# A change to a kernel

A Trainium2 kernel in Tile for eight cores. Each change is traced through the code before it is run; then its result is given, and at the end why.

## The inputs

From the reference program:

~~~python
D_MODEL = 1024
BATCH = 1
SEQ = 2048
DEPTH = 1
D_RNN = D_MODEL
RNN_BLOCKS = 16
RNN_BLOCK = D_RNN // RNN_BLOCKS
CONV_WIDTH = 4
LRU_C = 8.0
N_HEADS = 8
HEAD_DIM = D_MODEL // (2 * N_HEADS)
V_DIM = 2 * HEAD_DIM
D_QK = N_HEADS * 2 * HEAD_DIM
D_ATTN = N_HEADS * V_DIM
Q_BLOCK = 128
SPLIT_SIZES = (D_RNN, D_RNN, D_QK, D_QK, D_ATTN, D_ATTN, 2 * D_MODEL)
D_IN_TOTAL = sum(SPLIT_SIZES)
NORM_EPS = 1e-6
kernel_name = "hawk_diffattn_gated_parallel_block"
_first_inputs = setup_float32
_narrow_inputs = setup_float32
~~~

The reference program's inputs, by name, type and shape, before any split over the cores:

~~~text
x: bfloat16 [1, 2048, 1024]
pre_g: bfloat16 [1, 1024]
post_g: bfloat16 [1, 1024]
w_in: bfloat16 [1, 1024, 8192]
conv_w: bfloat16 [1, 4, 1024]
conv_b: bfloat16 [1, 1024]
lru_wa: bfloat16 [1, 16, 64, 64]
lru_ba: bfloat16 [1, 16, 64]
lru_wx: bfloat16 [1, 16, 64, 64]
lru_bx: bfloat16 [1, 16, 64]
lru_a: bfloat16 [1, 1024]
attn_lq1: bfloat16 [1, 64]
attn_lk1: bfloat16 [1, 64]
attn_lq2: bfloat16 [1, 64]
attn_lk2: bfloat16 [1, 64]
subln_g: bfloat16 [1, 128]
w_br_rnn: bfloat16 [1, 1024, 1024]
w_br_attn: bfloat16 [1, 1024, 1024]
w_out: bfloat16 [1, 1024, 1024]
~~~

## The kernel

This version passes the check below.

~~~python
import concourse.bass as bass
import concourse.tile as tile
from concourse import mybir
from concourse.kernels.custom_comms.mesh import (
    tile_mesh_allgather_device,
    tile_mesh_alltoall_device,
)
ALL = ("core_a", "core_b", "hbm")
F32 = mybir.dt.float32
BF = mybir.dt.bfloat16
ACT = mybir.ActivationFunctionType
ALU = mybir.AluOpType
AX = mybir.AxisListType
GROUPS = [list(range(8))]
EPS = 1e-6
LAM_INIT = 0.2
BOUND = 64.0
THR = (BOUND * 8.0) ** 2
def input_shard_spec():
    return {
        "conv_w": (None, None, ALL),
        "conv_b": (None, ALL),
        "lru_wa": (None, ALL, None, None),
        "lru_wx": (None, ALL, None, None),
        "lru_ba": (None, ALL, None),
        "lru_bx": (None, ALL, None),
        "lru_a": (None, ALL),
    }
def kernel(tc, ins, outs):
    nc = tc.nc
    out = outs[0]
    pid = nc.sync.partition_id()
    V, S, G, T = nc.vector, nc.scalar, nc.gpsimd, nc.tensor
    from contextlib import ExitStack
    with ExitStack() as st:
        cst = st.enter_context(tc.tile_pool(name="cst", bufs=1))
        big = st.enter_context(tc.tile_pool(name="big", bufs=1))
        ov = st.enter_context(tc.tile_pool(name="ov", bufs=1))
        wk = st.enter_context(tc.tile_pool(name="wk", bufs=2))
        sm = st.enter_context(tc.tile_pool(name="sm", bufs=4))
        pp = st.enter_context(tc.tile_pool(name="pp", bufs=2, space=bass.MemoryType.PSUM))
        ps_s = st.enter_context(tc.tile_pool(name="pss", bufs=2, space=bass.MemoryType.PSUM))
        ps_o = st.enter_context(tc.tile_pool(name="pso", bufs=2, space=bass.MemoryType.PSUM))
        ET = mybir.EngineType
        man = ExitStack()
        man.enter_context(tc.manual_schedule(engines={ET.PE, ET.SP, ET.Pool}))
        ug = [[ov.tile([128, 8, 4, 128], BF, name=f"ug{p}{h}", offset=p * 16384 + h * 8192) for h in range(2)] for p in range(2)]
        wgm = ov.tile([128, 8, 2048], BF, name="wgm", offset=32768)
        wA = ov.tile([128, 8, 6, 128], BF, name="wA", offset=81920)
        xo = big.tile([128, 2, 1024], BF, name="xo")
        for p in range(2):
            nc.sync.dma_start(out=xo[:, p, :], in_=ins["x"][0, bass.ds(pid * 128 + p * 1024, 128), :])
        wv = ins["w_in"].rearrange("o (t p) f -> p (o t) f", p=128)
        def load_wA(part):
            return nc.sync.dma_start(out=wA[:, :, part, :], in_=wv[:, :, bass.ds(pid * 128 + part * 1024, 128)])
        def load_wgm(c):
            return nc.sync.dma_start(out=wgm[:, :, c * 512:(c + 1) * 512], in_=wv[:, :, 6144 + c * 512:6144 + (c + 1) * 512])
        load_wA(2)
        load_wA(3)
        load_wgm(0)
        prm = cst.tile([32, 128], BF, name="prm")
        V.memset(prm[:], 0.0)
        S.dma_start(out=prm[0:8, :], in_=ins["pre_g"][0].rearrange("(t p) -> t p", p=128))
        S.dma_start(out=prm[8:12, :], in_=ins["conv_w"][0])
        S.dma_start(out=prm[12:13, :], in_=ins["conv_b"][:, :])
        S.dma_start(out=prm[13:14, :], in_=ins["lru_ba"][0].rearrange("g j -> (g j)").unsqueeze(0))
        G.dma_start(out=prm[14:15, :], in_=ins["lru_bx"][0].rearrange("g j -> (g j)").unsqueeze(0))
        G.dma_start(out=prm[15:16, :], in_=ins["lru_a"][:, :])
        G.dma_start(out=prm[16:17, :], in_=ins["subln_g"][:, :])
        ident = cst.tile([128, 128], BF, name="ident")
        G.memset(ident[:], 1.0)
        G.affine_select(out=ident[:], in_=ident[:], pattern=[[-1, 128]], compare_op=ALU.is_equal, fill=0.0, base=0, channel_multiplier=1)
        mhalf = cst.tile([128, 8], F32, name="mhalf")
        G.memset(mhalf[:], -0.5)
        def rsqrt(dst, src, n):
            G.tensor_tensor(dst, src, mhalf[:, 0:n], ALU.pow)
        qz = big.tile([128, 2, 2048], BF, name="qz")
        kz = big.tile([128, 2, 2048], BF, name="kz")
        lo, hi = slice(0, 64), slice(64, 128)
        V.memset(kz[hi, 0, :], 0.0)
        V.memset(kz[lo, 1, :], 0.0)
        uo = big.tile([128, 2, 8, 128], BF, name="uo")
        prmf = cst.tile([128, 32], F32, name="prmf")
        uns = []
        for p in range(2):
            sq = wk.tile([128, 1024], BF, tag="sq", name="sq", bufs=1)
            ss = sm.tile([128, 1], F32, tag="ss", name="ss")
            S.activation(sq[:], xo[:, p, :], ACT.Square, accum_out=ss[:])
            ms = sm.tile([128, 1], F32, tag="ms", name="ms")
            V.tensor_scalar(ms[:], ss[:], 1.0 / 1024, EPS, ALU.mult, ALU.add)
            rs = sm.tile([128, 1], F32, tag="rs", name="rs")
            rsqrt(rs[:], ms[:], 1)
            un = wk.tile([128, 1024], BF, tag="un", name="un")
            V.tensor_scalar(un[:], xo[:, p, :], rs[:], None, ALU.mult)
            uns.append(un)
        late = []
        with tc.collective(replica_groups=GROUPS, shared_outs=[ug[p][h][:] for p in range(2) for h in range(2)], sems=4, stream="u") as cc:
            incs = []
            for p in range(2):
                for h in range(2):
                    pt = ps_s.tile([128, 4, 128], BF, tag="s", name="pt")
                    for t in range(4):
                        T.transpose(pt[:, t, :], uns[p][:, (h * 4 + t) * 128:(h * 4 + t + 1) * 128], ident[:])
                    if p == 0 and h == 0:
                        ppr = pp.tile([128, 32], BF, tag="p", name="ppr")
                        T.transpose(ppr[:], prm[:], ident[0:32, 0:32])
                        V.tensor_copy(prmf[:], ppr[:])
                    V.tensor_tensor(uo[:, p, h * 4:h * 4 + 4, :], pt[:], prmf[:, h * 4:h * 4 + 4].unsqueeze(2).to_broadcast([128, 4, 128]), ALU.mult)
                    k = p * 2 + h
                    incs.append(cc.remote_dma_broadcast_einops(
                        ug[p][h][:].rearrange("p r t k -> p r (t k)"), uo[:, p, h * 4:h * 4 + 4, :].rearrange("p t k -> p (t k)"),
                        remote_sem=cc.sems[k], repeat="R p f -> S p R f"))
            trig = cc.last_trigger.ins.name
            for k in range(4):
                cc.wait_inc(cc.sems[k], incs[k], acquire=[ug[k // 2][k % 2][:]])
        for f, arg in ((load_wA, 0), (load_wA, 4), (load_wA, 5), (load_wA, 1), (load_wgm, 1), (load_wgm, 2), (load_wgm, 3)):
            ld = f(arg)
            if not late:
                tc.add_manual_dep(ld.ins, trig, mybir.DependencyInfo(mybir.DependencyClass.Sync, mybir.DependencyReason.DATA), reason="loads after the sends")
            late.append(ld)
        wg = cst.tile([128, 2, 128], BF, name="wg")
        V.memset(wg[:], 0.0)
        for i, n in enumerate(("lru_wa", "lru_wx")):
            for g in range(2):
                nc.sync.dma_start(out=wg[g * 64:(g + 1) * 64, i, g * 64:(g + 1) * 64], in_=ins[n][0, g])
        lam_in = cst.tile([128, 4, 64], BF, name="lam_in")
        for i, n in enumerate(("attn_lq1", "attn_lk1", "attn_lq2", "attn_lk2")):
            nc.sync.dma_start(out=lam_in[:, i, :], in_=ins[n][0, :].partition_broadcast(128))
        post_b = cst.tile([128, 1024], BF, name="post_b")
        nc.sync.dma_start(out=post_b[:], in_=ins["post_g"][0, :].partition_broadcast(128))
        G.memset(qz[hi, 0, :], 0.0)
        G.memset(qz[lo, 1, :], 0.0)
        for r in (64, 96):
            V.memset(kz[r:r + 1, 0, :], 1.0)
            V.memset(kz[r - 64:r - 63, 1, :], 1.0)
        bones = cst.tile([128, 128], BF, name="bones")
        G.memset(bones[:], 0.0)
        G.memset(bones[0:64, 0:64], 1.0)
        G.memset(bones[64:128, 64:128], 1.0)
        onec = cst.tile([128, 1], BF, name="onec")
        G.memset(onec[:], 1.0)
        xr = big.tile([128, 3 + 2048], BF, name="xr")
        G.memset(xr[:, 0:3], 0.0)
        va = big.tile([128, 16, 129], BF, name="va")
        G.memset(va[:, :, 128:129], 1.0)
        hb = cst.tile([128, 2], F32, name="hb")
        V.tensor_scalar(hb[:], prmf[:, 13:15], 0.5, None, ALU.mult)
        cwf = prmf[:, 8:12]
        ab = cst.tile([128, 4], F32, name="ab")
        S.activation(ab[:, 0:1], prmf[:, 15:16], ACT.Abs)
        S.activation(ab[:, 0:1], ab[:, 0:1], ACT.Exp, scale=-1.0)
        S.activation(ab[:, 0:1], ab[:, 0:1], ACT.Ln, bias=1.0)
        V.tensor_scalar(ab[:, 1:2], prmf[:, 15:16], -1.0, 0.0, ALU.mult, ALU.max)
        V.tensor_tensor(ab[:, 2:3], ab[:, 0:1], ab[:, 1:2], ALU.add)
        sp4 = cst.tile([128, 2], F32, name="sp4")
        V.tensor_scalar(sp4[:, 0:1], ab[:, 2:3], 4.0, None, ALU.mult)
        V.tensor_scalar(sp4[:, 1:2], ab[:, 2:3], -4.0, None, ALU.mult)
        subf = cst.tile([128, 1], F32, name="subf")
        V.tensor_scalar(subf[:], prmf[:, 16:17], (1.0 - LAM_INIT) * 0.5, None, ALU.mult)
        gt = big.tile([128, 2, 8, 256], BF, name="gt")
        def gm_unit(u):
            ps = pp.tile([128, 2, 256], F32, tag="p", name="ps")
            for j in range(2):
                col = (u * 2 + j) * 128
                for t in range(8):
                    T.matmul(ps[:, j, :], wgm[:, t, col:col + 128], uo[:, :, t, :], start=t == 0, stop=t == 7)
                if j == 0:
                    yield
            tg = wk.tile([128, 2, 256], BF, tag="tg", name="tg", bufs=1)
            S.activation(tg[:], ps[:], ACT.Tanh, scale=0.5)
            d = (u % 4) * 2
            V.tensor_scalar(gt[:, u // 4, d:d + 2, :], tg[:], 0.5, 0.5, ALU.mult, ALU.add)
            yield
        for u in range(2):
            for _ in gm_unit(u):
                pass
        def mm(ps, part, c, ts):
            for t in ts:
                T.matmul(ps, wA[:, t, part, :], ug[c // 2][t // 4][:, (c % 2) * 4:(c % 2) * 4 + 4, t % 4, :], start=t == 0, stop=t == 7)
        nmx = cst.tile([128, 2, 4], F32, name="nmx")
        def qk_mm(tiles, p, h):
            for cc_ in range(2):
                for n in range(2):
                    mm(tiles[cc_][:, n, :], 2 + n, p * 2 + cc_, range(h * 4, h * 4 + 4))
        def qk_evac(tiles, p):
            res = []
            for cc_ in range(2):
                c = p * 2 + cc_
                tk = slice(c * 512, (c + 1) * 512)
                for n, z in ((0, qz), (1, kz)):
                    ps = tiles[cc_][:, n, :]
                    V.tensor_copy(z[lo, 0, tk], ps[lo, :])
                    if n == 0:
                        V.tensor_copy(z[hi, 1, tk], ps[hi, :])
                    else:
                        S.copy(z[hi, 1, tk], ps[hi, :])
                    sqn = wk.tile([128, 512], BF, tag="sqn", name="sqn", bufs=4)
                    S.activation(sqn[:], ps, ACT.Square)
                    res.append((n, c, sqn))
            return res
        def qk_norm(res):
            for n, c, sqn in res:
                pn = ps_o.tile([128, 512], F32, tag="o", name="pn")
                T.matmul(pn[:], bones[:], sqn[:], start=True, stop=True)
                V.reduce_max(nmx[:, n, c:c + 1], pn[:], axis=AX.X)
        t0 = [ps_s.tile([128, 2, 512], F32, tag="s", name="pqk") for _ in range(2)]
        qk_mm(t0, 0, 0)
        qk_mm(t0, 0, 1)
        r0 = qk_evac(t0, 0)
        t1 = [ps_s.tile([128, 2, 512], F32, tag="s", name="pqk") for _ in range(2)]
        qk_mm(t1, 1, 0)
        qk_norm(r0)
        qk_mm(t1, 1, 1)
        r1 = qk_evac(t1, 1)
        sza = big.tile([128, 16, 128], BF, name="sza")
        def vza(u):
            ps = pp.tile([128, 2, 256], F32, tag="p", name="ps")
            for j in range(2):
                ti = u * 2 + j
                for t in range(8):
                    T.matmul(ps[:, j, :], ug[ti // 8][t // 4][:, ti % 8, t % 4, :], wA[:, t, 4:6, :], start=t == 0, stop=t == 7)
            ti = u * 2
            V.tensor_copy(va[:, ti:ti + 2, 0:128], ps[:, :, 0:128])
            tz = wk.tile([128, 2, 128], F32, tag="tz", name="tz")
            S.activation(tz[:], ps[:, :, 128:256], ACT.Tanh, scale=0.5)
            V.scalar_tensor_tensor(sza[:, ti:ti + 2, :], tz[:], 1.0, ps[:, :, 128:256], ALU.add, ALU.mult)
        yrs = big.tile([128, 8, 2, 128], BF, name="yrs")
        a = ov.tile([128, 2048], F32, name="a", offset=65536)
        m2 = ov.tile([128, 2048], F32, name="m2", offset=73728)
        bb = ov.tile([128, 2048], F32, name="bb", offset=94208)
        def xr_proj(c):
            ps = pp.tile([128, 512], F32, tag="p", name="ps")
            mm(ps[:], 0, c, range(8))
            V.tensor_copy(xr[:, 3 + c * 512:3 + (c + 1) * 512], ps[:])
            xc = wk.tile([128, 512], F32, tag="xc", name="xc", bufs=1)
            V.tensor_scalar(xc[:], xr[:, c * 512:c * 512 + 512], cwf[:, 0:1], prmf[:, 12:13], ALU.mult, ALU.add)
            for k in range(1, 3):
                V.scalar_tensor_tensor(xc[:], xr[:, c * 512 + k:c * 512 + k + 512], cwf[:, k:k + 1], xc[:], ALU.mult, ALU.add)
            xb = wk.tile([128, 512], BF, tag="xb", name="xb")
            V.scalar_tensor_tensor(xb[:], xr[:, c * 512 + 3:c * 512 + 515], cwf[:, 3:4], xc[:], ALU.mult, ALU.add)
            return xb
        def lru_in(c, xb):
            tk = slice(c * 512, (c + 1) * 512)
            pr = pp.tile([128, 512], F32, tag="p", name="pr")
            T.matmul(pr[:], wg[:, 0, :], xb[:], start=True, stop=True)
            tr = wk.tile([128, 512], F32, tag="tr", name="tr")
            S.activation(tr[:], pr[:], ACT.Tanh, bias=hb[:, 0:1], scale=0.5)
            pi = pp.tile([128, 512], F32, tag="p", name="pi")
            T.matmul(pi[:], wg[:, 1, :], xb[:], start=True, stop=True)
            ti_ = wk.tile([128, 512], F32, tag="ti", name="ti_", bufs=1)
            S.activation(ti_[:], pi[:], ACT.Tanh, bias=hb[:, 1:2], scale=0.5)
            S.activation(a[:, tk], tr[:], ACT.Exp, bias=sp4[:, 1:2], scale=sp4[:, 1:2])
            th = wk.tile([128, 512], F32, tag="th", name="th", bufs=1)
            S.activation(th[:], tr[:], ACT.Tanh, bias=sp4[:, 0:1], scale=sp4[:, 0:1])
            V.tensor_tensor(tr[:], a[:, tk], a[:, tk], ALU.mult)
            V.scalar_tensor_tensor(m2[:, tk], tr[:], 1.0, th[:], ALU.add, ALU.mult)
            V.scalar_tensor_tensor(bb[:, tk], ti_[:], 1.0, xb[:], ALU.add, ALU.mult)
        xbs = {}
        for step in ("x0", "x1", "n", "v0", "l0", "v1", "x2", "l1", "v2", "x3", "l2", "v3", "v4", "l3", "v5", "v6", "v7"):
            k = step[1:]
            if step == "n":
                qk_norm(r1)
                nm2 = cst.tile([128, 4], F32, name="nm2")
                V.tensor_reduce(nm2[:, 0:2], nmx[:], AX.X, ALU.max)
                V.tensor_tensor(nm2[:, 2:3], nm2[:, 0:1], nm2[:, 1:2], ALU.mult)
                okb = cst.tile([128, 1], BF, name="okb")
                V.tensor_scalar(okb[:], nm2[:, 2:3], THR, None, ALU.is_le)
            elif step[0] == "x":
                xbs[k] = xr_proj(int(k))
            elif step[0] == "l":
                lru_in(int(k), xbs[k])
                if k == "0":
                    pk = ps_o.tile([1, 1], F32, tag="o", name="pk")
                    T.matmul(pk[:], okb[:], onec[:], start=True, stop=True)
                    oki = cst.tile([1, 1], mybir.dt.int32, name="oki")
                    V.tensor_copy(oki[:], pk[:])
            else:
                vza(int(k))
        lam_t = cst.tile([128, 64], F32, name="lam_t")
        lam_s = cst.tile([128, 4], F32, name="lam_s")
        for i in range(2):
            V.scalar_tensor_tensor(lam_t[:], lam_in[:, 2 * i, :], 1.0, lam_in[:, 2 * i + 1, :], ALU.mult, ALU.mult, accum_out=lam_s[:, i:i + 1])
        S.activation(lam_s[:, 0:2], lam_s[:, 0:2], ACT.Exp)
        V.tensor_tensor(lam_s[:, 2:3], lam_s[:, 0:1], lam_s[:, 1:2], ALU.subtract)
        lam = cst.tile([128, 1], F32, name="lam")
        V.tensor_scalar(lam[:], lam_s[:, 2:3], LAM_INIT, None, ALU.add)
        man.close()
        nok = nc.values_load(oki[0:1, 0:1], min_val=0, max_val=128)
        with tc.If(nok < 128, preferred_fallthrough_block=False):
            nmz = big.tile([128, 2, 128], BF, name="nmz")
            V.memset(nmz[:], 0.0)
            for i in range(16):
                qs = slice(i * 128, (i + 1) * 128)
                nk = (i + 1) * 128
                nch = (nk + 511) // 512
                mx = sm.tile([128, 2, 4], F32, tag="mx", name="mx")
                for c in range(2):
                    for ch in range(nch):
                        w = min(512, nk - ch * 512)
                        ps = pp.tile([128, 512], F32, tag="p", name="ps")
                        last = ch == nch - 1
                        T.matmul(ps[:, 0:w], qz[:, c, qs], kz[:, c, ch * 512:ch * 512 + w], start=True, stop=True)
                        if last:
                            dm = wk.tile([128, 128], F32, tag="dm", name="dm")
                            V.tensor_copy(dm[:], ps[:, w - 128:w])
                            G.affine_select(out=dm[:], in_=dm[:], pattern=[[-1, 128]], compare_op=ALU.is_ge, fill=-3e38, base=0, channel_multiplier=1)
                            V.reduce_max(mx[:, c, ch:ch + 1], dm[:], axis=AX.X)
                            if w > 128:
                                m1 = sm.tile([128, 1], F32, tag="m1", name="m1")
                                V.reduce_max(m1[:], ps[:, 0:w - 128], axis=AX.X)
                                V.tensor_tensor(mx[:, c, ch:ch + 1], mx[:, c, ch:ch + 1], m1[:], ALU.max)
                        else:
                            V.reduce_max(mx[:, c, ch:ch + 1], ps[:], axis=AX.X)
                nf = sm.tile([128, 2], F32, tag="nf", name="nf")
                V.tensor_reduce(nf[:], mx[:, :, 0:nch], AX.X, ALU.max, negate=True)
                for c in range(2):
                    r = 64 - 64 * c
                    V.tensor_copy(nmz[:, c, r:r + 1], nf[:, c:c + 1])
                    V.tensor_tensor(nmz[:, c, r + 32:r + 33], nf[:, c:c + 1], nmz[:, c, r:r + 1], ALU.subtract)
                    pm = ps_o.tile([128, 128], BF, tag="o", name="pm")
                    T.transpose(pm[:], nmz[:, c, :], ident[:])
                    for rr in (r, r + 32):
                        V.tensor_copy(qz[rr:rr + 1, c, qs], pm[rr:rr + 1, :])
        man2 = ExitStack()
        man2.enter_context(tc.manual_schedule(engines={ET.PE, ET.SP}))
        W = {}
        def rnn_out():
            S.activation(m2[:], m2[:], ACT.Sqrt)
            h = m2
            for c in range(4):
                tk = slice(c * 512, (c + 1) * 512)
                V.scalar_tensor_tensor(bb[:, tk], bb[:, tk], 0.5, m2[:, tk], ALU.mult, ALU.mult)
                V.tensor_tensor_scan(h[:, tk], a[:, tk], bb[:, tk], 0.0 if c == 0 else h[:, c * 512 - 1:c * 512], ALU.mult, ALU.add)
                ps = pp.tile([128, 512], F32, tag="p", name="ps")
                mm(ps[:], 1, c, range(4))
                yield
                mm(ps[:], 1, c, range(4, 8))
                tz2 = wk.tile([128, 512], F32, tag="tz2", name="tz2", bufs=1)
                S.activation(tz2[:], ps[:], ACT.Tanh, scale=0.5)
                V.scalar_tensor_tensor(tz2[:], tz2[:], 1.0, ps[:], ALU.add, ALU.mult)
                s0 = (c % 2) * 4
                V.scalar_tensor_tensor(
                    yrs[:, s0:s0 + 4, c // 2, :], h[:, tk].rearrange("p (s k) -> p s k", s=4), 0.5,
                    tz2[:].rearrange("p (s k) -> p s k", s=4), ALU.mult, ALU.mult)
                yield
            W["yrv"] = ov.tile([128, 8, 2, 128], BF, name="yrv", offset=90112)
            tile_mesh_alltoall_device(
                tc, W["yrv"][:].rearrange("p r a k -> p r (a k)"), yrs[:].rearrange("p r a k -> p r (a k)"), replica_groups=GROUPS, stream="r")
            for n, o, s in (("wbr", 0, "w_br_rnn"), ("wba", 16384, "w_br_attn"), ("wo", 65536, "w_out")):
                W[n] = ov.tile([128, 8, 1024], BF, name=n, offset=o)
                nc.sync.dma_start(out=W[n][:], in_=ins[s].rearrange("o (t p) f -> p (o t) f", p=128))
        def gms():
            for u in range(2, 8):
                yield from gm_unit(u)
        def br_r():
            trg = W["trg"] = ov.tile([128, 8, 256], BF, name="trg", offset=81920)
            for d2 in range(4):
                ps = pp.tile([128, 2, 256], F32, tag="p", name="ps")
                for j in range(2):
                    dt = d2 * 2 + j
                    for e in range(8):
                        T.matmul(ps[:, j, :], W["wbr"][:, e, dt * 128:(dt + 1) * 128], W["yrv"][:, e, :, :], start=e == 0, stop=e == 7)
                    if j == 0:
                        yield
                V.tensor_tensor(trg[:, d2 * 2:d2 * 2 + 2, :], ps[:], gt[:, 0, d2 * 2:d2 * 2 + 2, :], ALU.mult)
                yield
        yas = [big.tile([128, 8, 128], BF, name=f"yas{p}") for p in range(2)]
        yav = [big.tile([128, 8, 128], BF, name=f"yav{p}") for p in range(2)]
        def tail(p):
            pk_ = slice(p * 128, (p + 1) * 128)
            mT = ov.tile([128, 8, 128], BF, name=f"mT{p}", offset=86016 + p * 2048)
            for d4 in range(2):
                ps = pp.tile([128, 4, 128], F32, tag="p", name="ps")
                for j in range(4):
                    dt = d4 * 4 + j
                    for e in range(8):
                        T.matmul(ps[:, j, :], W["wba"][:, e, dt * 128:(dt + 1) * 128], yav[p][:, e, :], start=e == 0, stop=e == 7)
                    if j == 1:
                        yield
                tm = wk.tile([128, 4, 128], F32, tag="tm", name="tm", bufs=1)
                V.tensor_tensor(tm[:], ps[:], gt[:, 1, d4 * 4:d4 * 4 + 4, pk_], ALU.mult)
                V.tensor_tensor(mT[:, d4 * 4:d4 * 4 + 4, :], tm[:], W["trg"][:, d4 * 4:d4 * 4 + 4, pk_], ALU.add)
                yield
            yy = wk.tile([128, 2, 512], F32, tag="yy", name="yy", bufs=1)
            s2 = sm.tile([128, 2], F32, tag="s2", name="s2")
            ysq = wk.tile([128, 512], BF, tag="sq", name="ysq", bufs=1)
            for n in range(2):
                ps = pp.tile([128, 512], F32, tag="p", name="ps")
                for dt in range(8):
                    T.matmul(ps[:], mT[:, dt, :], W["wo"][:, dt, n * 512:(n + 1) * 512], start=dt == 0, stop=dt == 7)
                    if dt == 3:
                        yield
                S.activation(ysq[:], ps[:], ACT.Square, accum_out=s2[:, n:n + 1])
                V.tensor_tensor(yy[:, n, :], ps[:], post_b[:, n * 512:(n + 1) * 512], ALU.mult)
                if n == 0:
                    yield
            ss = sm.tile([128, 1], F32, tag="ss", name="ss")
            V.tensor_tensor(ss[:], s2[:, 0:1], s2[:, 1:2], ALU.add)
            ms = sm.tile([128, 1], F32, tag="ms", name="ms")
            V.tensor_scalar(ms[:], ss[:], 1.0 / 1024, EPS, ALU.mult, ALU.add)
            rs = sm.tile([128, 1], F32, tag="rs", name="rs")
            rsqrt(rs[:], ms[:], 1)
            ot = wk.tile([128, 1024], BF, tag="un", name="ot")
            V.scalar_tensor_tensor(ot[:], yy[:].rearrange("p n f -> p (n f)"), rs[:], xo[:, p, :], ALU.mult, ALU.add)
            og = ov.tile([128, 8, 1024], BF, name=f"og{p}", offset=32768 + p * 16384)
            tile_mesh_allgather_device(tc, og[:], ot[:], "R p f -> S p R f", replica_groups=GROUPS, stream=f"o{p}")
            nc.sync.dma_start(
                out=out[0, p * 1024:(p + 1) * 1024, :].rearrange("(r k) f -> k r f", r=8), in_=og[:]
            )
            yield
        batches = [(i, j0, min(4, i + 1 - j0)) for i in range(16) for j0 in range(0, i + 1, 4)]
        pts, pos = {}, {}
        def emit_S(b):
            i, j0, n = batches[b]
            qs = slice(i * 128, (i + 1) * 128)
            ps = ps_s.tile([128, 4, 2, 128], F32, tag="s", name="ps")
            for jj in range(n):
                j = j0 + jj
                for c in range(2):
                    T.matmul(ps[:, jj, c, :], kz[:, c, j * 128:(j + 1) * 128], qz[:, c, qs], start=True, stop=True)
            pt = wk.tile([128, 4, 2, 128], BF, tag="pt", name="pt", bufs=3)
            S.activation(pt[:, 0:n], ps[:, 0:n], ACT.Exp, scale=0.125)
            if j0 + n == i + 1:
                G.affine_select(out=pt[:, n - 1], in_=pt[:, n - 1], pattern=[[0, 2], [1, 128]], compare_op=ALU.is_ge, fill=0.0, base=0, channel_multiplier=-1)
            pts[b] = pt
        def emit_AV(b):
            i, j0, n = batches[b]
            if j0 == 0:
                pos[i] = ps_o.tile([128, 2, 256], F32, tag="o", name="po")
            po, pt = pos[i], pts.pop(b)
            for jj in range(n):
                j = j0 + jj
                for c in range(2):
                    T.matmul(po[:, c, 0:129], pt[:, jj, c, :], va[:, j, :], start=j == 0 and c == 0, stop=j == i, skip_group_check=True)
            if j0 + n < i + 1:
                return None
            ri = sm.tile([128, 2], F32, tag="ri", name="ri")
            V.reciprocal(ri[:], po[:, :, 128])
            l2 = sm.tile([128, 1], F32, tag="l2", name="l2")
            V.tensor_tensor(l2[:], ri[:, 1:2], lam[:], ALU.mult)
            t2 = wk.tile([128, 128], F32, tag="t2", name="t2")
            V.tensor_scalar(t2[:], po[:, 1, 0:128], l2[:], None, ALU.mult)
            o = wk.tile([128, 128], F32, tag="o", name="o")
            V.scalar_tensor_tensor(o[:], po[:, 0, 0:128], ri[:, 0:1], t2[:], ALU.mult, ALU.subtract)
            osq = wk.tile([128, 128], F32, tag="osq", name="osq")
            ss = sm.tile([128, 1], F32, tag="ss", name="ss")
            V.scalar_tensor_tensor(osq[:], o[:], 1.0, o[:], ALU.mult, ALU.mult, accum_out=ss[:])
            ms = sm.tile([128, 1], F32, tag="ms", name="ms")
            V.tensor_scalar(ms[:], ss[:], 1.0 / 128, EPS, ALU.mult, ALU.add)
            rs = sm.tile([128, 1], F32, tag="rs", name="rs")
            rsqrt(rs[:], ms[:], 1)
            ya = wk.tile([128, 128], BF, tag="ya", name="ya", bufs=3)
            V.scalar_tensor_tensor(ya[:], o[:], rs[:], sza[:, i, :], ALU.mult, ALU.mult)
            return ya
        def emit_T(i, ya):
            pm = pp.tile([128, 128], BF, tag="p", name="pm")
            T.transpose(pm[:], ya[:], ident[:])
            V.tensor_scalar(yas[i // 8][:, i % 8, :], pm[:], subf[:], None, ALU.mult)
            if i % 8 == 7:
                tile_mesh_alltoall_device(tc, yav[i // 8][:], yas[i // 8][:], replica_groups=GROUPS, stream=f"a{i // 8}")
        def chain():
            yield from rnn_out()
            yield from gms()
            yield from br_r()
        fill = chain()
        quota, done, total = 0.0, 0, 28
        pend = []
        emit_S(0)
        for b in range(len(batches)):
            if b + 1 < len(batches):
                emit_S(b + 1)
            quota += 1.0 if b < 12 else 16.0 / 28
            while done < min(total, int(quota + 1e-6)):
                next(fill, None)
                done += 1
            ya = emit_AV(b)
            pend = [(d - 1, i, y) for d, i, y in pend]
            while pend and pend[0][0] <= 0:
                emit_T(*pend.pop(0)[1:])
            if ya is not None:
                pend.append((2, batches[b][0], ya))
        for _ in fill:
            pass
        t0_ = tail(0)
        next(t0_)
        next(t0_)
        next(t0_)
        for _, i, y in pend:
            emit_T(i, y)
        for _ in t0_:
            pass
        for _ in tail(1):
            pass
        man2.close()
~~~

## The check

Each version is built for the chip and then run in the instruction-level simulator with its race detector on. The run must end, and the outputs must be finite and agree with the reference within bounds. A version can fail by a data race, a semaphore race, a deadlock, NaN or inf, wrong values, a read of memory that it has not written, or a refusal by the build. The simulator fills memory that was never written with NaN and refuses most reads of bytes that still belong to an earlier tile. Tile gives a tile its slot at its first write; tiles of one tag take their slots in the order in which the code first writes them, while other ready work may be reordered; a deadlock over slots is found when the kernel is built.

## Change 1, to the kernel above

~~~diff
--- before.py
+++ after.py
@@ -1,10 +1,8 @@
 import concourse.bass as bass
 import concourse.tile as tile
 from concourse import mybir
-from concourse.kernels.custom_comms.mesh import (
-    tile_mesh_allgather_device,
-    tile_mesh_alltoall_device,
-)
+from concourse.kernels.custom_comms.mesh import tile_mesh_alltoall_device
+from concourse.replica_groups import get_cc_xor_peer_info
 ALL = ("core_a", "core_b", "hbm")
 F32 = mybir.dt.float32
 BF = mybir.dt.bfloat16
@@ -54,10 +52,11 @@
         def load_wA(part):
             return nc.sync.dma_start(out=wA[:, :, part, :], in_=wv[:, :, bass.ds(pid * 128 + part * 1024, 128)])
         def load_wgm(c):
-            return nc.sync.dma_start(out=wgm[:, :, c * 512:(c + 1) * 512], in_=wv[:, :, 6144 + c * 512:6144 + (c + 1) * 512])
+            c0, c1 = c
+            return nc.sync.dma_start(out=wgm[:, :, c0:c1], in_=wv[:, :, 6144 + c0:6144 + c1])
+        load_wgm((0, 256))
         load_wA(2)
         load_wA(3)
-        load_wgm(0)
         prm = cst.tile([32, 128], BF, name="prm")
         V.memset(prm[:], 0.0)
         S.dma_start(out=prm[0:8, :], in_=ins["pre_g"][0].rearrange("(t p) -> t p", p=128))
@@ -113,7 +112,7 @@
             trig = cc.last_trigger.ins.name
             for k in range(4):
                 cc.wait_inc(cc.sems[k], incs[k], acquire=[ug[k // 2][k % 2][:]])
-        for f, arg in ((load_wA, 0), (load_wA, 4), (load_wA, 5), (load_wA, 1), (load_wgm, 1), (load_wgm, 2), (load_wgm, 3)):
+        for f, arg in ((load_wA, 4), (load_wA, 5), (load_wA, 0), (load_wA, 1), (load_wgm, (256, 1024)), (load_wgm, (1024, 2048))):
             ld = f(arg)
             if not late:
                 tc.add_manual_dep(ld.ins, trig, mybir.DependencyInfo(mybir.DependencyClass.Sync, mybir.DependencyReason.DATA), reason="loads after the sends")
@@ -130,9 +129,6 @@
         nc.sync.dma_start(out=post_b[:], in_=ins["post_g"][0, :].partition_broadcast(128))
         G.memset(qz[hi, 0, :], 0.0)
         G.memset(qz[lo, 1, :], 0.0)
-        for r in (64, 96):
-            V.memset(kz[r:r + 1, 0, :], 1.0)
-            V.memset(kz[r - 64:r - 63, 1, :], 1.0)
         bones = cst.tile([128, 128], BF, name="bones")
         G.memset(bones[:], 0.0)
         G.memset(bones[0:64, 0:64], 1.0)
@@ -143,6 +139,11 @@
         G.memset(xr[:, 0:3], 0.0)
         va = big.tile([128, 16, 129], BF, name="va")
         G.memset(va[:, :, 128:129], 1.0)
+        half = cst.tile([128, 1], F32, name="half")
+        G.memset(half[:], 0.5)
+        for r in (64, 96):
+            G.memset(kz[r:r + 1, 0, :], 1.0)
+            G.memset(kz[r - 64:r - 63, 1, :], 1.0)
         hb = cst.tile([128, 2], F32, name="hb")
         V.tensor_scalar(hb[:], prmf[:, 13:15], 0.5, None, ALU.mult)
         cwf = prmf[:, 8:12]
@@ -171,9 +172,8 @@
             d = (u % 4) * 2
             V.tensor_scalar(gt[:, u // 4, d:d + 2, :], tg[:], 0.5, 0.5, ALU.mult, ALU.add)
             yield
-        for u in range(2):
-            for _ in gm_unit(u):
-                pass
+        for _ in gm_unit(0):
+            pass
         def mm(ps, part, c, ts):
             for t in ts:
                 T.matmul(ps, wA[:, t, part, :], ug[c // 2][t // 4][:, (c % 2) * 4:(c % 2) * 4 + 4, t % 4, :], start=t == 0, stop=t == 7)
@@ -228,54 +228,22 @@
         a = ov.tile([128, 2048], F32, name="a", offset=65536)
         m2 = ov.tile([128, 2048], F32, name="m2", offset=73728)
         bb = ov.tile([128, 2048], F32, name="bb", offset=94208)
-        def xr_proj(c):
-            ps = pp.tile([128, 512], F32, tag="p", name="ps")
-            mm(ps[:], 0, c, range(8))
-            V.tensor_copy(xr[:, 3 + c * 512:3 + (c + 1) * 512], ps[:])
-            xc = wk.tile([128, 512], F32, tag="xc", name="xc", bufs=1)
-            V.tensor_scalar(xc[:], xr[:, c * 512:c * 512 + 512], cwf[:, 0:1], prmf[:, 12:13], ALU.mult, ALU.add)
-            for k in range(1, 3):
-                V.scalar_tensor_tensor(xc[:], xr[:, c * 512 + k:c * 512 + k + 512], cwf[:, k:k + 1], xc[:], ALU.mult, ALU.add)
-            xb = wk.tile([128, 512], BF, tag="xb", name="xb")
-            V.scalar_tensor_tensor(xb[:], xr[:, c * 512 + 3:c * 512 + 515], cwf[:, 3:4], xc[:], ALU.mult, ALU.add)
-            return xb
-        def lru_in(c, xb):
-            tk = slice(c * 512, (c + 1) * 512)
-            pr = pp.tile([128, 512], F32, tag="p", name="pr")
-            T.matmul(pr[:], wg[:, 0, :], xb[:], start=True, stop=True)
-            tr = wk.tile([128, 512], F32, tag="tr", name="tr")
-            S.activation(tr[:], pr[:], ACT.Tanh, bias=hb[:, 0:1], scale=0.5)
-            pi = pp.tile([128, 512], F32, tag="p", name="pi")
-            T.matmul(pi[:], wg[:, 1, :], xb[:], start=True, stop=True)
-            ti_ = wk.tile([128, 512], F32, tag="ti", name="ti_", bufs=1)
-            S.activation(ti_[:], pi[:], ACT.Tanh, bias=hb[:, 1:2], scale=0.5)
-            S.activation(a[:, tk], tr[:], ACT.Exp, bias=sp4[:, 1:2], scale=sp4[:, 1:2])
-            th = wk.tile([128, 512], F32, tag="th", name="th", bufs=1)
-            S.activation(th[:], tr[:], ACT.Tanh, bias=sp4[:, 0:1], scale=sp4[:, 0:1])
-            V.tensor_tensor(tr[:], a[:, tk], a[:, tk], ALU.mult)
-            V.scalar_tensor_tensor(m2[:, tk], tr[:], 1.0, th[:], ALU.add, ALU.mult)
-            V.scalar_tensor_tensor(bb[:, tk], ti_[:], 1.0, xb[:], ALU.add, ALU.mult)
-        xbs = {}
-        for step in ("x0", "x1", "n", "v0", "l0", "v1", "x2", "l1", "v2", "x3", "l2", "v3", "v4", "l3", "v5", "v6", "v7"):
-            k = step[1:]
-            if step == "n":
-                qk_norm(r1)
-                nm2 = cst.tile([128, 4], F32, name="nm2")
-                V.tensor_reduce(nm2[:, 0:2], nmx[:], AX.X, ALU.max)
-                V.tensor_tensor(nm2[:, 2:3], nm2[:, 0:1], nm2[:, 1:2], ALU.mult)
-                okb = cst.tile([128, 1], BF, name="okb")
-                V.tensor_scalar(okb[:], nm2[:, 2:3], THR, None, ALU.is_le)
-            elif step[0] == "x":
-                xbs[k] = xr_proj(int(k))
-            elif step[0] == "l":
-                lru_in(int(k), xbs[k])
-                if k == "0":
-                    pk = ps_o.tile([1, 1], F32, tag="o", name="pk")
-                    T.matmul(pk[:], okb[:], onec[:], start=True, stop=True)
-                    oki = cst.tile([1, 1], mybir.dt.int32, name="oki")
-                    V.tensor_copy(oki[:], pk[:])
-            else:
-                vza(int(k))
+        for u in range(3):
+            vza(u)
+        qk_norm(r1)
+        nm2 = cst.tile([128, 4], F32, name="nm2")
+        V.tensor_reduce(nm2[:, 0:2], nmx[:], AX.X, ALU.max)
+        V.tensor_tensor(nm2[:, 2:3], nm2[:, 0:1], nm2[:, 1:2], ALU.mult)
+        okb = cst.tile([128, 1], BF, name="okb")
+        V.tensor_scalar(okb[:], nm2[:, 2:3], THR, None, ALU.is_le)
+        for u in range(3, 6):
+            vza(u)
+        pk = ps_o.tile([1, 1], F32, tag="o", name="pk")
+        T.matmul(pk[:], okb[:], onec[:], start=True, stop=True)
+        oki = cst.tile([1, 1], mybir.dt.int32, name="oki")
+        V.tensor_copy(oki[:], pk[:])
+        for u in range(6, 8):
+            vza(u)
         lam_t = cst.tile([128, 64], F32, name="lam_t")
         lam_s = cst.tile([128, 4], F32, name="lam_s")
         for i in range(2):
@@ -324,45 +292,88 @@
         man2 = ExitStack()
         man2.enter_context(tc.manual_schedule(engines={ET.PE, ET.SP}))
         W = {}
-        def rnn_out():
-            S.activation(m2[:], m2[:], ACT.Sqrt)
+        def xr_proj(c):
+            ps = pp.tile([128, 512], F32, tag="p", name="ps")
+            mm(ps[:], 0, c, range(4))
+            yield
+            mm(ps[:], 0, c, range(4, 8))
+            V.tensor_copy(xr[:, 3 + c * 512:3 + (c + 1) * 512], ps[:])
+            xc = wk.tile([128, 512], F32, tag="xc", name="xc", bufs=1)
+            V.tensor_scalar(xc[:], xr[:, c * 512:c * 512 + 512], cwf[:, 0:1], prmf[:, 12:13], ALU.mult, ALU.add)
+            for k in range(1, 3):
+                V.scalar_tensor_tensor(xc[:], xr[:, c * 512 + k:c * 512 + k + 512], cwf[:, k:k + 1], xc[:], ALU.mult, ALU.add)
+            xb = W[f"xb{c}"] = wk.tile([128, 512], BF, tag="xb", name="xb")
+            V.scalar_tensor_tensor(xb[:], xr[:, c * 512 + 3:c * 512 + 515], cwf[:, 3:4], xc[:], ALU.mult, ALU.add)
+            yield
+        def lru(c):
+            xb = W[f"xb{c}"]
+            tk = slice(c * 512, (c + 1) * 512)
+            pr = pp.tile([128, 512], F32, tag="p", name="pr")
+            T.matmul(pr[:], wg[:, 0, :], xb[:], start=True, stop=True)
+            tr = wk.tile([128, 512], F32, tag="tr", name="tr")
+            S.activation(tr[:], pr[:], ACT.Tanh, bias=hb[:, 0:1], scale=0.5)
+            pi = pp.tile([128, 512], F32, tag="p", name="pi")
+            T.matmul(pi[:], wg[:, 1, :], xb[:], start=True, stop=True)
+            ti_ = wk.tile([128, 512], F32, tag="ti", name="ti_", bufs=1)
+            S.activation(ti_[:], pi[:], ACT.Tanh, bias=hb[:, 1:2], scale=0.5)
+            S.activation(a[:, tk], tr[:], ACT.Exp, bias=sp4[:, 1:2], scale=sp4[:, 1:2])
+            th = wk.tile([128, 512], F32, tag="th", name="th", bufs=1)
+            S.activation(th[:], tr[:], ACT.Tanh, bias=sp4[:, 0:1], scale=sp4[:, 0:1])
+            V.tensor_tensor(tr[:], a[:, tk], a[:, tk], ALU.mult)
+            V.scalar_tensor_tensor(m2[:, tk], tr[:], 1.0, th[:], ALU.add, ALU.mult)
+            G.tensor_tensor(m2[:, tk], m2[:, tk], half[:].to_broadcast([128, 512]), ALU.pow)
+            V.scalar_tensor_tensor(bb[:, tk], ti_[:], 1.0, xb[:], ALU.add, ALU.mult)
+            V.scalar_tensor_tensor(bb[:, tk], bb[:, tk], 0.5, m2[:, tk], ALU.mult, ALU.mult)
             h = m2
-            for c in range(4):
-                tk = slice(c * 512, (c + 1) * 512)
-                V.scalar_tensor_tensor(bb[:, tk], bb[:, tk], 0.5, m2[:, tk], ALU.mult, ALU.mult)
-                V.tensor_tensor_scan(h[:, tk], a[:, tk], bb[:, tk], 0.0 if c == 0 else h[:, c * 512 - 1:c * 512], ALU.mult, ALU.add)
-                ps = pp.tile([128, 512], F32, tag="p", name="ps")
-                mm(ps[:], 1, c, range(4))
-                yield
-                mm(ps[:], 1, c, range(4, 8))
-                tz2 = wk.tile([128, 512], F32, tag="tz2", name="tz2", bufs=1)
-                S.activation(tz2[:], ps[:], ACT.Tanh, scale=0.5)
-                V.scalar_tensor_tensor(tz2[:], tz2[:], 1.0, ps[:], ALU.add, ALU.mult)
-                s0 = (c % 2) * 4
-                V.scalar_tensor_tensor(
-                    yrs[:, s0:s0 + 4, c // 2, :], h[:, tk].rearrange("p (s k) -> p s k", s=4), 0.5,
-                    tz2[:].rearrange("p (s k) -> p s k", s=4), ALU.mult, ALU.mult)
-                yield
+            V.tensor_tensor_scan(h[:, tk], a[:, tk], bb[:, tk], 0.0 if c == 0 else h[:, c * 512 - 1:c * 512], ALU.mult, ALU.add)
+        def zr_proj(c):
+            tk = slice(c * 512, (c + 1) * 512)
+            ps = pp.tile([128, 512], F32, tag="p", name="ps")
+            mm(ps[:], 1, c, range(4))
+            yield
+            mm(ps[:], 1, c, range(4, 8))
+            tz2 = wk.tile([128, 512], F32, tag="tz2", name="tz2", bufs=1)
+            S.activation(tz2[:], ps[:], ACT.Tanh, scale=0.5)
+            V.scalar_tensor_tensor(tz2[:], tz2[:], 1.0, ps[:], ALU.add, ALU.mult)
+            s0 = (c % 2) * 4
+            V.scalar_tensor_tensor(
+                yrs[:, s0:s0 + 4, c // 2, :], m2[:, tk].rearrange("p (s k) -> p s k", s=4), 0.5,
+                tz2[:].rearrange("p (s k) -> p s k", s=4), ALU.mult, ALU.mult)
+            yield
+        def rnn():
+            yield from xr_proj(0)
+            yield from xr_proj(1)
+            lru(0)
+            yield from xr_proj(2)
+            lru(1)
+            yield from xr_proj(3)
+            lru(2)
+            yield from zr_proj(0)
+            lru(3)
+            for c in range(1, 4):
+                yield from zr_proj(c)
             W["yrv"] = ov.tile([128, 8, 2, 128], BF, name="yrv", offset=90112)
             tile_mesh_alltoall_device(
                 tc, W["yrv"][:].rearrange("p r a k -> p r (a k)"), yrs[:].rearrange("p r a k -> p r (a k)"), replica_groups=GROUPS, stream="r")
-            for n, o, s in (("wbr", 0, "w_br_rnn"), ("wba", 16384, "w_br_attn"), ("wo", 65536, "w_out")):
+            for n, o, src in (("wbr", 0, "w_br_rnn"), ("wba", 16384, "w_br_attn"), ("wo", 65536, "w_out")):
                 W[n] = ov.tile([128, 8, 1024], BF, name=n, offset=o)
-                nc.sync.dma_start(out=W[n][:], in_=ins[s].rearrange("o (t p) f -> p (o t) f", p=128))
+                nc.sync.dma_start(out=W[n][:], in_=ins[src].rearrange("o (t p) f -> p (o t) f", p=128))
         def gms():
-            for u in range(2, 8):
+            for u in range(1, 8):
                 yield from gm_unit(u)
-        def br_r():
-            trg = W["trg"] = ov.tile([128, 8, 256], BF, name="trg", offset=81920)
-            for d2 in range(4):
-                ps = pp.tile([128, 2, 256], F32, tag="p", name="ps")
-                for j in range(2):
-                    dt = d2 * 2 + j
+        def br_r(p):
+            if p == 0:
+                W["trg"] = ov.tile([128, 2, 8, 128], BF, name="trg", offset=81920)
+            pk_ = slice(p * 128, (p + 1) * 128)
+            for d4 in range(2):
+                ps = pp.tile([128, 4, 128], F32, tag="p", name="ps")
+                for j in range(4):
+                    dt = d4 * 4 + j
                     for e in range(8):
-                        T.matmul(ps[:, j, :], W["wbr"][:, e, dt * 128:(dt + 1) * 128], W["yrv"][:, e, :, :], start=e == 0, stop=e == 7)
-                    if j == 0:
+                        T.matmul(ps[:, j, :], W["wbr"][:, e, dt * 128:(dt + 1) * 128], W["yrv"][:, e, p, :], start=e == 0, stop=e == 7)
+                    if j == 1:
                         yield
-                V.tensor_tensor(trg[:, d2 * 2:d2 * 2 + 2, :], ps[:], gt[:, 0, d2 * 2:d2 * 2 + 2, :], ALU.mult)
+                V.tensor_tensor(W["trg"][:, p, d4 * 4:d4 * 4 + 4, :], ps[:], gt[:, 0, d4 * 4:d4 * 4 + 4, pk_], ALU.mult)
                 yield
         yas = [big.tile([128, 8, 128], BF, name=f"yas{p}") for p in range(2)]
         yav = [big.tile([128, 8, 128], BF, name=f"yav{p}") for p in range(2)]
@@ -379,7 +390,7 @@
                         yield
                 tm = wk.tile([128, 4, 128], F32, tag="tm", name="tm", bufs=1)
                 V.tensor_tensor(tm[:], ps[:], gt[:, 1, d4 * 4:d4 * 4 + 4, pk_], ALU.mult)
-                V.tensor_tensor(mT[:, d4 * 4:d4 * 4 + 4, :], tm[:], W["trg"][:, d4 * 4:d4 * 4 + 4, pk_], ALU.add)
+                V.tensor_tensor(mT[:, d4 * 4:d4 * 4 + 4, :], tm[:], W["trg"][:, p, d4 * 4:d4 * 4 + 4, :], ALU.add)
                 yield
             yy = wk.tile([128, 2, 512], F32, tag="yy", name="yy", bufs=1)
             s2 = sm.tile([128, 2], F32, tag="s2", name="s2")
@@ -391,22 +402,38 @@
                     if dt == 3:
                         yield
                 S.activation(ysq[:], ps[:], ACT.Square, accum_out=s2[:, n:n + 1])
-                V.tensor_tensor(yy[:, n, :], ps[:], post_b[:, n * 512:(n + 1) * 512], ALU.mult)
+                V.scalar_tensor_tensor(yy[:, n, :], ps[:], 32.0, post_b[:, n * 512:(n + 1) * 512], ALU.mult, ALU.mult)
                 if n == 0:
                     yield
-            ss = sm.tile([128, 1], F32, tag="ss", name="ss")
-            V.tensor_tensor(ss[:], s2[:, 0:1], s2[:, 1:2], ALU.add)
             ms = sm.tile([128, 1], F32, tag="ms", name="ms")
-            V.tensor_scalar(ms[:], ss[:], 1.0 / 1024, EPS, ALU.mult, ALU.add)
+            V.tensor_scalar(ms[:], s2[:, 1:2], s2[:, 0:1], 1024.0 * EPS, ALU.add, ALU.add)
             rs = sm.tile([128, 1], F32, tag="rs", name="rs")
             rsqrt(rs[:], ms[:], 1)
             ot = wk.tile([128, 1024], BF, tag="un", name="ot")
-            V.scalar_tensor_tensor(ot[:], yy[:].rearrange("p n f -> p (n f)"), rs[:], xo[:, p, :], ALU.mult, ALU.add)
+            for n in range(2):
+                cs = slice(n * 512, (n + 1) * 512)
+                V.scalar_tensor_tensor(ot[:, cs], yy[:, n, :], rs[:], xo[:, p, cs], ALU.mult, ALU.add)
             og = ov.tile([128, 8, 1024], BF, name=f"og{p}", offset=32768 + p * 16384)
-            tile_mesh_allgather_device(tc, og[:], ot[:], "R p f -> S p R f", replica_groups=GROUPS, stream=f"o{p}")
-            nc.sync.dma_start(
-                out=out[0, p * 1024:(p + 1) * 1024, :].rearrange("(r k) f -> k r f", r=8), in_=og[:]
-            )
+            with tc.collective(replica_groups=GROUPS, shared_outs=[og[:]], sems=2, stream=f"o{p}") as cc:
+                for arm in tc.SwitchCoreId([ET.Pool], n=256):
+                    me = arm.logical % 8
+                    to = get_cc_xor_peer_info(arm.logical, me, node_id_4=arm.node_id_4)
+                    for n in range(2):
+                        cs = slice(n * 512, (n + 1) * 512)
+                        cc.remote_dma(og[:, me, cs], ot[:, cs], remote_sem=cc.sems[n], pid=to.peer_pid,
+                                      routing_id=to.peer_routing_id, dma_engine_mask=to.peer_dma_mask)
+                    if me == 0:
+                        inc = sum(
+                            bin(get_cc_xor_peer_info(arm.logical ^ r, r, node_id_4=arm.node_id_4).peer_dma_mask).count("1")
+                            for r in range(8))
+                        for n in range(2):
+                            cc.wait_inc(cc.sems[n], inc, acquire=[og[:, :, n * 512:(n + 1) * 512]])
+            with tc.If(pid == 0, preferred_fallthrough_block=True):
+                for n in range(2):
+                    cs = slice(n * 512, (n + 1) * 512)
+                    nc.sync.dma_start(
+                        out=out[0, p * 1024:(p + 1) * 1024, cs].rearrange("(r k) f -> k r f", r=8), in_=og[:, :, cs]
+                    )
             yield
         batches = [(i, j0, min(4, i + 1 - j0)) for i in range(16) for j0 in range(0, i + 1, 4)]
         pts, pos = {}, {}
@@ -459,35 +486,31 @@
             if i % 8 == 7:
                 tile_mesh_alltoall_device(tc, yav[i // 8][:], yas[i // 8][:], replica_groups=GROUPS, stream=f"a{i // 8}")
         def chain():
-            yield from rnn_out()
+            yield from rnn()
             yield from gms()
-            yield from br_r()
+            yield from br_r(0)
+            yield from tail(0)
         fill = chain()
-        quota, done, total = 0.0, 0, 28
         pend = []
         emit_S(0)
         for b in range(len(batches)):
             if b + 1 < len(batches):
                 emit_S(b + 1)
-            quota += 1.0 if b < 12 else 16.0 / 28
-            while done < min(total, int(quota + 1e-6)):
-                next(fill, None)
-                done += 1
+            next(fill, None)
             ya = emit_AV(b)
             pend = [(d - 1, i, y) for d, i, y in pend]
             while pend and pend[0][0] <= 0:
                 emit_T(*pend.pop(0)[1:])
             if ya is not None:
                 pend.append((2, batches[b][0], ya))
+        held = br_r(1)
+        next(held)
+        next(held)
+        for _, i, y in pend:
+            emit_T(i, y)
         for _ in fill:
             pass
-        t0_ = tail(0)
-        next(t0_)
-        next(t0_)
-        next(t0_)
-        for _, i, y in pend:
-            emit_T(i, y)
-        for _ in t0_:
+        for _ in held:
             pass
         for _ in tail(1):
             pass
~~~

### Trace

1. The hunks in order.
- Imports: `tile_mesh_allgather_device` is dropped and `get_cc_xor_peer_info` added.
- `load_wgm` takes a column pair. Columns 0..256 load first; the late loads are reordered.
- `kz` ones rows move from V to G, and a new `half` [128,1] F32 is set to 0.5.
- Only `gm_unit(0)` runs early.
- `xr_proj`, the LRU and their steps leave the first region, where only `vza`, `qk_norm(r1)` and `pk` remain.
- In the second region, `rnn()` interleaves `xr_proj`, `lru` and `zr_proj`; `Sqrt` becomes a G `pow`.
- `gms` covers units 1..7. `br_r(p)` and `trg` [128,2,8,128] are split by p.
- The tail's norm is rescaled. The final allgather becomes a hand-written collective and the store sits under `tc.If(pid == 0)`.
- The batch loop takes one `next(fill, None)` per batch; `br_r(1)` is `held` for the end.

2. Loads of `wgm`. Are all 2048 columns written before use? The ranges are (0,256), (256,1024) and (1024,2048), with no gap. `gm_unit(0)` reads `col` 0 and 128 only, up to 256. Units 1..7 read 256..2048. For `wA`, parts 2 and 3 load first, then 4, 5, 0, 1; all six are loaded. The `late` dependency still attaches to the first load after the sends. Closed.

3. `kz` ones. `G.memset(kz[r:r + 1, 0, :], 1.0)` has start partitions 64 and 96 for c=0, and 0 and 32 for c=1. The earlier V zero fill of the same half is a tracked WAW. The evacuation writes `z[lo, 0]` and `z[hi, 1]`, the other halves, so no copy erases the ones. Pool is in order in this region and the only data dependence of the memsets is on V's zero fill. Closed.

4. First region without the LRU. The `sqn` tag has 4 slots: r0 takes four, `qk_norm(r0)` releases them, r1 takes four, and `qk_norm(r1)` comes after three `vza` units. `vza` uses tags "p" and "tz", neither tied to `sqn`. `okb` is written before `pk`'s matmul, and `oki` before `values_load`. `nmx` columns 0..3 are all written: two by r0, two by r1. Closed.

5. The new generator count. `rnn` yields 4×2 + 4×2 = 16, `gms` 7×2 = 14, `br_r(0)` 4 and `tail(0)` 4+2+1+1 = 8: 42 in all. Batches number 4×(1+2+3+4) = 40. So the loop leaves `tail(0)` at its sixth yield, after n=0. Is `yav[0]` exchanged before `tail(0)` reads it? Tail starts on call 35, b=34. Query block 7 ends at b=11 and `emit_T` comes by b=13. Closed.

6. PSUM tag "p", 2 slots, PE in program order. With `xr_proj(0)` half done its `ps` holds one slot. With `xr_proj(1)` half done, an `emit_T` between takes the other and V evacuates it. `lru(0)` runs after `xr_proj(1)` has ended, so `pr` and `pi` take both slots; the next `ps` waits on the Tanh reading `pr`, which needs `wg`, `xb` and `hb`. At the end `tail(0)` is paused after `yy[:, 0]` is written, so it holds no bank; `held` completes one whole `ps` in two nexts; then `emit_T`, the rest of `tail(0)`, the rest of `held`, and `tail(1)`. No more than two are ever live. Accumulation halves start at t==0 and stop at t==7 in one bank, so no group is interrupted by another in that bank. In `br_r`, four groups share a bank one after another; the Trainium skill's PSUM page says a new `first_mm` clears bits, not data, so finished groups survive. Closed.

7. SBUF tags in `lru`. `xb` has 2 slots: xb2's first write needs xb0 free, last read by `lru(0)`, which is emitted earlier. xb3 needs `lru(1)`, also earlier. `ti` and `th` have one slot each, freed by V operations that wait for ACT alone. `xc` of chunk 2 follows chunk 1's last read. Closed.

8. The G power. `G.tensor_tensor(m2[:, tk], m2[:, tk], half[:].to_broadcast([128, 512]), ALU.pow)` has all SBUF operands in fp32; the PSUM ban for GpSimd is not touched. `rsqrt` already uses this op. Is the base ever negative? `th` is tanh of `sp4*(tr+1)`, with `sp4` ≥ 0 and tr ≥ -1, times a²+1, so it is non-negative. The value 0 gives 0. Then bb gets 0.5 times the root, and the scan overwrites m2 only after bb has read it. Chunk c starts from `h[:, c*512-1]`, written by the previous `lru`. `lru(2)` and `lru(3)` write later columns than `zr_proj(0)` reads. Closed.

9. Overlays. `wA` ends at 94208; `yrv` (90112..94208), `trg` (81920..86016) and the `mT` tiles (86016..90112) overwrite it after `zr_proj(3)`, its last reader. `wo` (65536..81920) replaces `a` and `m2`, last read by `lru(3)` and `zr_proj(3)`. `wbr` and `wba` replace `ug`, also finished. `og0` and `og1` replace `wgm` at 32768..65536, and all gm units precede `tail(0)`. `trg` is created by `br_r(0)` before `held` begins, and `held` finishes p=1 before `tail(1)` reads it. Closed.

10. Tail numbers. `ms` = s2[1] + s2[0] + 1024·EPS; to the power -0.5 and times 32 this equals (ss/1024 + EPS)^-0.5. The 32 is in `yy`. A pointer scalar with an fp32 immediate is within the VectorE scalar operands, and only one tensor input is PSUM. Both `ot` halves are written before the sends. Closed.

11. The collective. `to = get_cc_xor_peer_info(arm.logical, me, ...)` addresses logical ^ me, and me ^ me = 0: every core sends to core 0 of its group. Slot `og[:, me, cs]` is distinct per sender, so no two writers overlap. `remote_sem=cc.sems[n]` separates the halves, so a count for one half cannot be met by the other. Core 0 waits for the sum over r of the mask counts of sender `arm.logical ^ r` with distance r, the same arguments each sender uses. Counts therefore agree, r=0 included. Other cores receive nothing and wait for nothing, so no stray increment reaches them. Does core 0's wait block its peers? Its sends precede the wait in its arm, and each peer's send does not need core 0's `og` data. The readiness handshake inside `tc.collective` is not printed.

12. The store. `tc.If(pid == 0)` runs two DMAs on SP reading `og[:, :, cs]` after the acquires on Pool. Together they cover 2×512 columns for each p, so core 0's output is whole. On other cores `og` is unwritten but unread. Two questions stay open: whether the comparison takes the replicated output from core 0 alone, and whether an If is accepted with SP under a manual schedule; the earlier If stands between `man.close()` and `man2`. The lines deciding both are not printed. The gather, wait and guard agree with each other on core 0.

13. Weighing. No printed line gives a race, a slot cycle or a wrong value. The riskiest new access is the read of `og` under the If, closed by `cc.wait_inc(cc.sems[n], inc, acquire=...)` on the one core that stores. The leftover risk is unwritten output on cores 1..7, then a build refusal of the If. The forecast is a pass.

Verdict before the run: it passes the check (chance of passing: 69 in 100).

### Result

The version passed the check.

## Why change 1 passed

A near version read memory that it had not written, or went out of bounds:

~~~text
concourse.bass_interp.WorkerFailure: Worker process crashed during simulation: 4 (exit code 1), 8 (exit code 1)
Worker 4 raised RuntimeError: Attempt to read data for sbuf tensor og0_2908 (id: 394) accessed memory that's potentially conflicting with
- wgm_126 (line 46, id: 10)
(The other workers' errors are in this exception's `raised`, and on stderr.)
~~~

From that version to this one:

~~~diff
--- before.py
+++ after.py
@@ -429,9 +429,10 @@
                         for n in range(2):
                             cc.wait_inc(cc.sems[n], inc, acquire=[og[:, :, n * 512:(n + 1) * 512]])
-            for n in range(2):
-                cs = slice(n * 512, (n + 1) * 512)
-                nc.sync.dma_start(
-                    out=out[0, p * 1024:(p + 1) * 1024, cs].rearrange("(r k) f -> k r f", r=8), in_=og[:, :, cs]
-                )
+            with tc.If(pid == 0, preferred_fallthrough_block=True):
+                for n in range(2):
+                    cs = slice(n * 512, (n + 1) * 512)
+                    nc.sync.dma_start(
+                        out=out[0, p * 1024:(p + 1) * 1024, cs].rearrange("(r k) f -> k r f", r=8), in_=og[:, :, cs]
+                    )
             yield
         batches = [(i, j0, min(4, i + 1 - j0)) for i in range(16) for j0 in range(0, i + 1, 4)]
~~~

Every send uses `get_cc_xor_peer_info(arm.logical, me, ...)`, so it goes to `me ^ me = 0`: only the member with `me == 0` receives the eight row blocks of `og`. The other seven cores never get those bytes. On them the region of `og0` (offset 32768) still belongs to `wgm`, whose 32768 bytes per partition span 32768..65536. The line that keeps this right is `with tc.If(pid == 0, preferred_fallthrough_block=True):`, so only the receiving core reads `og`.

The near version differs only in lacking that If, and its store ran on every core. Its message names the pair: a read of `og0_2908` conflicting with `wgm_126`. The conflict fits a core that received nothing; how worker numbers 4 and 8 map to cores is not printed.

`cc.wait_inc(..., acquire=...)` cannot replace the guard. It executes nothing itself; a read after the join waits for the largest count over the arms, and the join pads the arms that announced less. A core with no data is therefore let through to the read. On core 0 the same declaration does order the read after all arrivals.

The rule that decides, no read of bytes still belonging to an earlier tile, comes from the stated check and the message.

On a chip. No chip run of this version is shown, and a pass in the simulator leaves that open.

The trace in hindsight. Steps 11 and 12 decided it: all sends go to core 0, and elsewhere `og` is "unwritten but unread". Step 11 is false in "wait for nothing": the join pads the other arms to the largest count. Its question whether "core 0's wait" blocks peers presumes a held engine; `wait_inc` executes nothing by default. Step 12 is false in "the acquires on Pool": the wait falls on SP's later read of `og`. Step 13 is right that `cc.wait_inc` closes the read on the one core that stores; the near run shows that the If is needed as well, to keep the other cores from reading. The recounts 42 yields, 40 batches, b=34 and the byte ranges hold. The pass settles two open doubts resting on unprinted lines: output stored by core 0 alone is accepted, and so is the If under the manual schedule.

To carry over. When an allgather is replaced by sends to one core, check that each later read of the destination runs only on that core; a count declared in one Switch arm does not mean the other cores' buffers hold data.
